# A change to a kernel

A Trainium2 kernel in raw Bass. Each change is traced through the code before it is run; then its result is given, and at the end why.

## The inputs

From the reference program:

~~~python
D_MODEL = 2048
BATCH = 1
SEQ = 256
DEPTH = 1
MIX_WIDTH = D_MODEL // 2
N_BRANCHES = 3
EPS = 1e-6
CHUNK = 128
GM_WIDTH = MIX_WIDTH
GM_GROUP_CH = 128
GM_GROUPS = GM_WIDTH // GM_GROUP_CH
S5_WIDTH = MIX_WIDTH
S5_GROUP_CH = 16
S5_GROUPS = S5_WIDTH // S5_GROUP_CH
S5_STATE = 64
DT_MIN = 1e-3
DT_MAX = 1e-1
SB_WIDTH = MIX_WIDTH
SB_HEAD_DIM = 128
SB_HEADS = SB_WIDTH // SB_HEAD_DIM
SB_BLOCK = 128
PROJ_COLS = 2 * GM_WIDTH + S5_WIDTH + 3 * SB_WIDTH + N_BRANCHES * D_MODEL
D_FF = 4 * D_MODEL
CHUNK_2 = 64
D_A = 768
K_A = 31
POOL_WINDOWS = (2, 4, 8, 16)
N_POOL_GROUPS = 4
POOL_GROUP = 128
D_B = N_POOL_GROUPS * POOL_GROUP
D_C = 768
K_C = 3
D_IN = 2 * D_A + D_B + 3 * D_C
N_BRANCH = 3
D_FF_2 = 4 * D_MODEL
_first_inputs = second_inputs
_narrow_inputs = second_inputs
_drawn_inputs = setup_inputs
def setup_inputs(seed=0):
    out = dict(first_inputs(seed))
    for name, value in second_inputs(seed + 1).items():
        if name != "x":
            out[name + "_2"] = value
    return out
def setup_inputs(seed=0):
    import zlib
    import numpy as np
    out = dict(_drawn_inputs(seed))
    spreads = {}
    factors = {'gm_norm_g': 3.339,
     's5_lambda_re': 64.0,
     's5_lambda_im': 30.184,
     's5_log_dt': 30.168,
     's5_b_re': 42.136,
     's5_b_im': 42.216,
     's5_c_re': 41.984,
     's5_c_im': 41.72,
     's5_b_glu': 29.852}
    for name, (base, spread) in spreads.items():
        noise = np.random.default_rng([zlib.crc32(name.encode()), seed]).standard_normal(out[name].shape)
        drawn = base * np.exp(spread * noise) if base else spread * noise
        out[name] = __import__('jax').numpy.asarray(drawn.astype(out[name].dtype))
    for name, factor in factors.items():
        out[name] = (out[name] * factor).astype(out[name].dtype)
    return out
~~~

## The kernel

This version passes the check below. Parts that the changes do not touch are left out, as marked.

~~~python
from contextlib import ExitStack
import numpy as np
import concourse.bass as bass
from concourse import mybir
F32 = mybir.dt.float32
F32R = mybir.dt.float32r
ALU = mybir.AluOpType
ACT = mybir.ActivationFunctionType
P = 128
D = 2048
L = 256
EPS = 1e-6
# ... lines 13 to 19 left out
NVEC = 118
V_N1, V_N2, V_MIX, V_MLP, V_GB, V_LG, V_LB, V_DB, V_PS, V_FIN, V_SD = 0, 16, 32, 48, 64, 72, 78, 84, 90, 94, 110
# ... lines 22 to 35 left out
def build(nc, a, out):
    ctx = ExitStack()
    def sem(name):
        return ctx.enter_context(nc.semaphore(name))
    def sb(name, shape, dt=F32, to=ctx):
        n = int(np.prod(shape[1:]))
        whole = -(-n // 32) * 32
        t = to.enter_context(nc.sbuf_tensor(name, [P, whole], dt))
        names = "abc"[:len(shape) - 1]
        return t[:, 0:n].rearrange(f"p ({' '.join(names)}) -> p {' '.join(names)}", **dict(zip(names, shape[1:])))
# ... lines 46 to 106 left out
    def last(*name):
        return UE[B[name]]
# ... lines 109 to 111 left out
    raw = [sem(f"raw{i}_landed") for i in range(NRAW)]
    hi, lo, mm = sem("unit_hi"), sem("unit_lo"), sem("unit_matmul")
    acc = [sem(f"acc{i}_evicted") for i in range(2)]
    full = [sem(f"tb{i}_full") for i in range(4)]
    free = [sem(f"tb{i}_free") for i in range(4)]
    ld = {n: sem("ld_" + n) for n in ("vec", "s5p", "cst", "s5b", "s5bt", "gmg", "gw", "s5c", "dw", "bgl", "x", "fg", "bglu2", "pm",
                                      "wgrp", "fg2")}
    ld_xt = [sem(f"ld_xt{k}") for k in range(8)]
    ld_x0 = [sem(f"ld_x0_{k}") for k in range(8)]
# ... lines 121 to 127 stand in the diff
    gx_done, powers, c_done, ws_done = sem("gain_x2"), sem("s5_powers"), sem("s5_c"), sem("gm_tril")
    ca_done, ab_done = sem("s5_ca"), sem("s5_ab")
    scan, ug_done = sem("s5_scan"), sem("s5_gelu")
    vn_done, sig, mgv = sem("gm_v_norm"), sem("gate_sigmoid"), sem("merged")
# ... lines 132 to 139 stand in the diff
    pool_hi = sem("pool_hi")
    x5_done, y_out, y_out_a = sem("final_gain"), sem("final_out"), sem("final_out_scalar")
    X = sb("X", [P, 2, D])
    XTH, XTL = sb("XTH", [P, 16, L], F32R), sb("XTL", [P, 16, L], F32R)
# ... lines 144 to 147 left out
    BS = sb("BS", [P, 2, 1024], to=pre)
    ABT = sb("ABT", [P, 2, 8, P], to=pre)
    pre.close()
    YAH, YAL = sb("YAH", [P, 8, L], F32R), sb("YAL", [P, 8, L], F32R)
    CST = sb("CST", [P, 5 * P])
    VEC = sb("VEC", [P, NVEC])
# ... lines 154 to 162 left out
    TB = [ctx.enter_context(nc.psum_tensor(f"TB{i}", [P, 512], F32)) for i in range(4)]
# ... lines 164 to 175 left out
    gain_x2 = stat(16)
# ... lines 177 to 212 left out
    CTV, CAV = ([t[:, i, :].rearrange("p (j c) -> p j c", c=32) for i in range(2)] for t in (CT, CA_))
    m1 = ExitStack()
# ... lines 215 to 221 stand in the diff
    MG = sb("MG", [P, 2, D], to=two)
    ZA = MG[:, :, :].rearrange("p a n -> p (a n)")[:, 0:3072].rearrange("p (a n) -> p a n", a=2)
    ZB = MG[:, :, :].rearrange("p a n -> p (a n)")[:, 3072:4096].rearrange("p (a n) -> p a n", a=2)
    ZCb = sb("ZCb", [P, 2 * 2304], to=two)
    ZC = ZCb[:, :].rearrange("p (a n) -> p a n", a=2)
    SG2 = ZCb[:, 0:2 * D].rearrange("p (a n) -> p a n", a=2)
    UA = sb("UA", [P, 6, 30 + L], to=two)
# ... lines 229 to 234 left out
    WG = sb("WG", [P, 4, P], to=two)
    WGC = sb("WGC", [P, 6, L], to=two)
    two.close()
    BG = VT[:, :, :].rearrange("p a n -> p (a n)")
    FG = ZCb[:, 0:D]
    m2 = ExitStack()
# ... lines 241 to 247 stand in the diff
    def banks(task, n, of):
        for i in range(n):
            b = of[i % len(of)]
            used[b] += 1
            TBU[task, i] = (b, used[b])
    banks("ab", 4, (0, 1, 2, 3))
# ... lines 254 to 258 left out
    banks("gm1", 4, (2, 3))
    for n in range(4):
        banks(("y", n), 1, (n,))
    banks("glu", 4, (0, 1, 2, 3))
    banks("at_t", 8, (0, 1, 2, 3))
    for hg in range(2):
# ... lines 265 to 290 stand in the diff
    at("x_norm", 10, 5)
    at("s5_mat", 14, 8)
# ... lines 293 to 324 left out
    for g, c in GATES:
        shut = 1 if c == 3 else 2
        at_front(("gate", g), last(g, c) + shut)
        at_front(("sigm", g), last(g, c) + shut + 1)
    for br in ("ba", "bc", "bb", "b2b", "b2c", "b2a"):
        for c in range(4):
# ... lines 331 to 353 stand in the diff
        at(("ev", "za"), max(last("za", c), last("o1", 7, 3) + 11))
    at(("ev", "za"), 560)
# ... lines 356 to 375 left out
    def evicted(e, *name):
        b = B[name]
        e.wait_ge(acc[b % 2], b // 2 + 1)
    def multiplied(e, *name):
        e.wait_ge(mm, last(*name) + 1)
    def filled(e, *use):
        b, n = TBU[use]
        e.wait_ge(full[b], n)
        return TB[b]
    def emptied(e, *use):
        b, n = TBU[use]
        e.wait_ge(free[b], n)
    def freed(ins, *use):
# ... lines 389 to 394 stand in the diff
            stream(u, lambda: [next(live[t], None) for t in before[u] if t in live])
            for t in behind[u]:
# ... lines 397 to 400 left out
    def _(e):
        e.dma_start(VEC[:, :], a["vecs"]).then_inc(ld["vec"], 16)
# ... lines 403 to 413 left out
        for u in range(NU):
            if u < len(early):
                dst, src, landed = early[u]
                e.dma_start(dst, src).then_inc(landed, 16)
            for n, (g, c) in enumerate(GATES):
                if u == first(g, c) + 6:
                    if n >= 2:
                        evicted(e, *GATES[n - 2])
# ... lines 422 to 424 left out
            if u == 132:
                for k in range(4):
# ... lines 427 to 434 stand in the diff
                e.dma_start(FG, row(a["final_g"], D)).then_inc(ld["fg"], 16)
                e.dma_start(BG, row(a["b_glu_2"][0], 1536)).then_inc(ld["bglu2"], 16)
# ... lines 437 to 455 stand in the diff
                e.wait_ge(lo, u - NRAW + 1)
            e.dma_start(RAW[u % NRAW][:, :, 0:n], w[2 * i * P:(2 * i + 2) * P, c0:c0 + n].rearrange("(t p) n -> p t n", p=P)
                        ).then_inc(raw[u % NRAW], 16)
        for c in range(2):
            for half in range(2):
# ... lines 461 to 464 left out
                e.dma_start(o[half, :, 1024 * c:1024 * c + 1024], X[:, half, 1024 * c:1024 * c + 1024]).then_inc(stored, 16)
        e.wait_ge(stored, 64)
    @blk.tensor
    def _(e):
        def bank(*use):
            b, n = TBU[use]
            if n > 1:
                e.wait_ge(free[b], n - 1)
            return TB[b], full[b]
        def transposes(t, src, n=2):
            for m in range(n):
                for half in range(2):
                    ins = e.transpose(t[:, m * L + half * P:m * L + half * P + P], src(m, half), IDENT)
            return ins
        def operands(b, i):
# ... lines 480 to 485 left out
            if kind == "b2b" and name[1] == 0:
                emptied(e, "wg", i)
            if kind in ("glu", "bb", "b2c", "b2a") and name[1] == 0:
                e.wait_ge(put_lo, PUT0[{"glu": "gt", "bb": "yb", "b2c": "yc2", "b2a": "ya2"}[kind]] + i + 1)
            if kind in ("ba", "glu", "bc", "bb", "b2b", "b2c", "b2a"):
# ... lines 491 to 504 stand in the diff
            if u == NU:
                return
# ... lines 507 to 509 left out
            xh, xl = operands(b, i)
# ... lines 511 to 521 left out
        def ut():
# ... lines 523 to 525 left out
            for k in range(4):
                t, done = bank("ut", k)
                transposes(t, lambda m, half: XIN[:, half, (2 * k + m) * P:(2 * k + m) * P + P]).then_inc(done, 1)
            yield
        def ab():
            e.wait_ge(ab_done, 2)
            e.wait_ge(ld["cst"], 16)
            for k in range(4):
                t, done = bank("ab", k)
# ... lines 535 to 537 left out
                ins.then_inc(done, 1)
                if k % 2:
                    yield
        def s5_bu(r):
# ... lines 542 to 546 left out
            to = [bank(("bu", r), i) for i in range(4)]
            for qq in range(2):
                q = 2 * r + qq
                for ri in range(2):
                    for k in range(2):
                        for i in range(4):
# ... lines 553 to 555 left out
                            if qq and ri and k:
                                ins.then_inc(to[i][1], 1)
            yield
        def k0():
            e.wait_ge(c_done, 6)
            t, done = bank("k0", 0)
# ... lines 562 to 567 left out
            ins.then_inc(done, 1)
            yield
        def s5_y(n):
# ... lines 571 to 574 left out
            t, done = bank(("y", n), 0)
# ... lines 576 to 593 left out
            ins.then_inc(done, 1)
            yield
        def gm(c):
            for half in range(2):
# ... lines 598 to 600 left out
                t, done = bank(f"gm{c}", half)
# ... lines 602 to 604 left out
                ins.then_inc(done, 1)
                yield
            for k in range(2):
                if k == 0:
                    emptied(e, f"gm{c}", 1)
                t, done = bank(f"gm{c}", 2 + k)
                transposes(t, lambda m, half: UG[c][:, half, (2 * k + m) * P:(2 * k + m) * P + P]).then_inc(done, 1)
                yield
        def glu_gate():
            for k in range(4):
                if k == 0:
                    e.wait_ge(glu_sig, 2)
                t, done = bank("glu", k)
                transposes(t, lambda m, half: SG[:, half, (2 * k + m) * P:(2 * k + m) * P + P]).then_inc(done, 1)
                yield
        def at_turn():
            for n in range(8):
                src, h = 1024 * (n // 4), 2 * (n % 4)
# ... lines 623 to 625 left out
                t, done = bank("at_t", n)
                transposes(t, lambda m, half: QKV[:, half, src + (h + m) * P:src + (h + m) * P + P]).then_inc(done, 1)
                yield
        def at_scores(hg):
            emptied(e, "at_t", 7)
            for hh in range(4):
                h = 4 * hg + hh
                t, done = bank(("at_z", hg), hh)
                e.matmul(t[:, 0:L], KT[:, h, 0:P], QT[:, h, :], start=True, stop=True)
                e.matmul(t[:, L:HW], KT[:, h, P:L], QT[:, h, P:L], start=True, stop=True).then_inc(done, 1)
            yield
        def at_after(hg):
            e.wait_ge(at_k, 2 * hg + 2)
            for hh in range(4):
                sp = SPb[:, hh * HW:hh * HW + HW]
                t, done = bank(("at_c", hg), hh)
# ... lines 642 to 644 left out
                e.matmul(t[:, L:HW], TRI, sp[:, L:HW], start=True, stop=True).then_inc(done, 1)
            yield
        def at_out(hg):
            e.wait_ge(at_e, hg + 1)
            for hp in range(2):
                t, done = bank(("at_o", hg), hp)
                for m in range(2):
# ... lines 652 to 655 left out
                    e.matmul(t[:, m * L + P:m * L + L], QKV[:, 0, vc:vc + P], w[:, P:L], start=True, stop=False)
# ... lines 657 to 675 stand in the diff
                    ready()
                t, done = bank(task, k)
                transposes(t, lambda m, half: src[:, half, (2 * k + m) * P:(2 * k + m) * P + P]).then_inc(done, 1)
                yield
        def conv_back():
            e.wait_ge(ca_tap, 31 * 6)
            for half in range(2):
                for q, (c0, n) in enumerate(((0, 4), (4, 2))):
                    t, done = bank("ca", 2 * half + q)
                    for m in range(n):
                        ins = e.transpose(t[:, m * P:m * P + P], CA[:, c0 + m, half * P:half * P + P], IDENT)
                    ins.then_inc(done, 1)
                yield
        def pool_means():
            evicted(e, "zb", 0)
            e.wait_ge(ld["pm"], 16)
            for g in range(0, 4, 2):
                t, done = bank("pm", g // 2)
# ... lines 694 to 697 left out
                ins.then_inc(done, 1)
                yield
        def pool_groups():
# ... lines 701 to 703 left out
            for g in range(0, 4, 2):
                t, done = bank("wg", g // 2)
                for m in range(2):
                    ins = e.matmul(t[:, m * L:m * L + L], WG[:, g + m, :], PT[:, g + m, :], start=True, stop=True)
                ins.then_inc(done, 1)
                yield
        tasks = {"ab": ab, "ut": ut, "k0": k0, "gm0": lambda: gm(0), "gm1": lambda: gm(1), "glu_gate": glu_gate, "at_t": at_turn,
# ... lines 711 to 716 left out
        for n in range(4):
            tasks["bu", n] = lambda n=n: s5_bu(n)
            tasks["y", n] = lambda n=n: s5_y(n)
        for hg in range(2):
# ... lines 721 to 728 stand in the diff
        def cut(u):
# ... lines 730 to 734 left out
            e.activation(WH[u % NSPL][:, :, 0:n], RAW[u % NRAW][:, :, 0:n], ACT.Copy).then_inc(hi, 1)
# ... lines 736 to 754 left out
        def pair(t, n=2):
            return t[:, 0:n * L].rearrange("p (m t) -> p m t", m=n)
        def x_split():
            e.wait_ge(ld["vec"], 16)
            for s in range(8):
                e.wait_ge(ld_xt[s], 16)
                for k in (2 * s, 2 * s + 1):
                    e.activation(XTH[:, k, :], XST[:, k, :], ACT.Copy, scale=VEC[:, V_N1 + k:V_N1 + k + 1]).then_inc(x_hi, 1)
# ... lines 763 to 838 left out
        def gm_turn(c):
            yield
            yield
            for k in range(2):
                t = filled(e, f"gm{c}", 2 + k)
                kk = 4 * c + 2 * k
                e.activation(YAH[:, kk:kk + 2, :], pair(t), ACT.Copy).then_inc(ya_hi, 1)
                yield
        def place(task, src, n):
            for k in range(0, n, 2):
                e.activation(YAH[:, k:k + 2, :], src[:, k:k + 2, :], ACT.Copy).then_inc(put_hi, 1)
# ... lines 850 to 878 left out
        def at_soft(hg):
# ... lines 880 to 883 left out
            e.activation(SPb, SPb, ACT.Exp, scale=-1.0).then_inc(at_s, 1)
# ... lines 885 to 891 left out
        def at_out(hg):
            if hg == 0:
                multiplied(e, "glu", 1)
            for hp in range(2):
                t = filled(e, ("at_o", hg), hp)
                k = 4 * hg + 2 * hp
                e.activation(YAH[:, k:k + 2, :], pair(t), ACT.Copy).then_inc(ya_hi, 1)
# ... lines 899 to 903 left out
        def sigmoid(g, SGx):
            cs = [c for h, c in GATES if h == g]
            for c in cs:
                evicted(e, g, c)
# ... lines 908 to 926 stand in the diff
                evicted(e, w, c)
                squares(X, r, c)
# ... lines 929 to 932 left out
        def hidden_out(tag, r):
            for j in range(8):
                for b in range(2):
                    hb, bl = HB[tag][b], B["h" + tag, j, b]
# ... lines 937 to 961 stand in the diff
                yield
            for c in range(4):
                evicted(e, "o" + tag, 7, c)
                squares(X, r, c)
# ... lines 966 to 1004 left out
        def zc_out():
            e.wait_ge(xf_done, 2)
            for c in range(5):
# ... lines 1008 to 1011 left out
                for half in range(2):
                    ins = e.activation(ZC[:, half, 512 * c:512 * c + n], ACC[:, 2 * (b % 2) + half, 0:n], ACT.Copy,
                                       scale=R23[:, half:half + 1])
# ... lines 1015 to 1041 left out
        def place_a():
            e.wait_ge(va_done, 3)
            multiplied(e, "b2c", 3)
            yield from place("ya2", CA, 6)
        tasks = {"x_split": x_split, "x_norm": x_norm, "s5_par": s5_par, "ab": ab, "ut": ut, "k0": k0, "v_norm": v_norm, "s5_gelu": s5_gelu, "gt": gt,
                 ("ev", "s5in"): lambda: scaled_out("s5in", 2, lambda half, c: XIN[:, half, 512 * c:512 * c + 512], ACT.Copy, R_X0),
# ... lines 1048 to 1058 stand in the diff
                 ("ev", "h1"): lambda: hidden_out("1", R_1), ("ev", "h2"): lambda: hidden_out("2", R_4),
                 ("ev", "o1"): lambda: o_squares("1", R_2), ("ev", "o2"): lambda: o_squares("2", R_5),
# ... lines 1061 to 1064 left out
        def qkv_out():
            for n in range(4):
                emptied(e, ("y", n), 0)
            yield from scaled_out("qkv", 6, lambda half, c: QKV[:, half, 512 * c:512 * c + 512], ACT.Copy, R_X0)
        for n in range(4):
            tasks["bu", n] = lambda n=n: s5_bu(n)
        for hg in range(2):
            for name, make in (("at_z", at_scores), ("at_s", at_soft), ("at_e", at_exp), ("at_o", at_out)):
# ... lines 1073 to 1080 stand in the diff
        e.wait_ge(rooted, rooted_at(R_5))
        e.wait_ge(x5_done, 4)
        e.activation(X[:, 1, 0:1024], X[:, 1, 0:1024], ACT.Copy, scale=RS[R_5][:, 1:2]).then_inc(y_out_a, 1)
    @blk.vector
    def _(e):
        def cut(u):
# ... lines 1087 to 1090 left out
            e.tensor_tensor(l, r, h, ALU.subtract).then_inc(lo, 1)
# ... lines 1092 to 1099 left out
        def root_sum(r):
            e.wait_ge(squared, SQUARED[r])
            e.tensor_reduce(TOT[r], SUMS[r], mybir.AxisListType.X, ALU.add).then_inc(rooted, 1)
# ... lines 1103 to 1107 left out
        def pair(t, n=2):
            return t[:, 0:n * L].rearrange("p (m t) -> p m t", m=n)
        def x_split():
            for k in range(16):
                e.wait_ge(x_hi, k + 1)
                e.scalar_tensor_tensor(out=XTL[:, k, :], in0=XST[:, k, :], scalar=VEC[:, V_N1 + k:V_N1 + k + 1], in1=XTH[:, k, :],
                                       op0=ALU.mult, op1=ALU.subtract).then_inc(x_lo, 1)
# ... lines 1115 to 1183 left out
        def s5_mat():
# ... lines 1185 to 1217 left out
            br, bi = (BS[:, k, :].rearrange("p (j c) -> p j c", c=32) for k in range(2))
# ... lines 1219 to 1304 left out
        def s5_y(n):
            t = filled(e, ("y", n), 0)
            for m in range(2):
                q = 2 * n + m
                for k in range(2):
                    u = UT[:, q, :].rearrange("p (c i k) -> p k c i", i=8, k=2)[:, k]
                    y = t[:, m * L + k * P:m * L + k * P + P].rearrange("p (i c) -> p c i", i=8)
                    ins = e.scalar_tensor_tensor(out=u, in0=u, scalar=VEC[:, V_SD + q:V_SD + q + 1], in1=y, op0=ALU.mult, op1=ALU.add)
# ... lines 1313 to 1324 left out
        def gm(c):
            evicted(e, "u", c)
            for half in range(2):
                t = filled(e, f"gm{c}", half)
                for g in range(4):
                    ug = UG[c][:, half, g * P:g * P + P]
                    ins = e.scalar_tensor_tensor(out=ug, in0=t[:, g * P:g * P + P], scalar=VEC[:, V_GB + 4 * c + g:V_GB + 4 * c + g + 1],
# ... lines 1332 to 1334 left out
            for k in range(2):
                kk = 4 * c + 2 * k
                low_part(YAL[:, kk:kk + 2, :], YAH[:, kk:kk + 2, :], ya_hi, YA0[f"gm{c}"] + k + 1, f"gm{c}", 2 + k)
                yield
        def low_part(dst, h, copied, n, *use):
            t = TB[TBU[use][0]]
            e.wait_ge(copied, n)
            freed(e.tensor_tensor(dst, pair(t), h, ALU.subtract), *use)
        def place(task, src, n):
            for k in range(0, n, 2):
                e.wait_ge(put_hi, PUT0[task] + k // 2 + 1)
                e.tensor_tensor(YAL[:, k:k + 2, :], src[:, k:k + 2, :], YAH[:, k:k + 2, :], ALU.subtract).then_inc(put_lo, 1)
                yield
        def glu_out():
            e.wait_ge(ld["bgl"], 16)
            for c in range(2):
                b = B["glu", c]
                multiplied(e, "glu", c)
                for half in range(2):
                    ins = e.tensor_tensor(SG[:, half, 512 * c:512 * c + 512], ACC[:, 2 * (b % 2) + half, :],
# ... lines 1355 to 1387 left out
        def gate_out(g, SGx, rs):
            for c in [c for h, c in GATES if h == g]:
# ... lines 1390 to 1398 left out
                if g == "g2a":
                    e.wait_ge(mgv, 8 + c + 1)
                e.wait_ge(ld_gb[n % 2], 16 * (n // 2 + 1))
                multiplied(e, g, c)
                for half in range(2):
                    ins = e.scalar_tensor_tensor(out=SGx[:, half, 512 * c:512 * c + 512], in0=ACC[:, 2 * (b % 2) + half, :],
# ... lines 1405 to 1420 left out
        def branch_next(br, g, SGx, M, merged):
            for c in range(4):
                b, cs = B[br, c], slice(512 * c, 512 * c + 512)
                e.wait_ge(sig, GN[g, c] + 1)
                multiplied(e, br, c)
                e.tensor_tensor(SGx[:, :, cs], ACC[:, 2 * (b % 2):2 * (b % 2) + 2, :], SGx[:, :, cs], ALU.mult
                                ).then_inc(acc[b % 2], 1)
                evicted(e, br, c)
                if merged % 8:
# ... lines 1430 to 1447 stand in the diff
            multiplied(e, *name)
            e.tensor_tensor(xv, xv, ACC[:, 2 * (b % 2):2 * (b % 2) + 2, :], ALU.add).then_inc(acc[b % 2], 1)
        def res_out(w):
            if w == "wo1":
# ... lines 1452 to 1459 left out
        def o_out(tag):
            for j in range(8):
                for c in range(4):
                    residual(("o" + tag, j, c), c)
                    if tag == "2" and j == 7 and c < 2:
                        e.wait_ge(squared, SQUARED[R_4] + 2 * c + 2)
                        evicted(e, "o2", 7, c)
                        if c == 0:
                            e.wait_ge(ld["fg2"], 16)
                        cs = slice(512 * c, 512 * c + 512)
# ... lines 1470 to 1502 stand in the diff
            yield
            for _ in range(4):
# ... lines 1505 to 1510 left out
        def za_out():
            e.wait_ge(ld["bglu2"], 16)
            e.wait_ge(r23_done, 1)
            for c in range(3):
                b = B["za", c]
                multiplied(e, "za", c)
                for half in range(2):
                    ins = e.scalar_tensor_tensor(out=ZA[:, half, 512 * c:512 * c + 512], in0=ACC[:, 2 * (b % 2) + half, :],
# ... lines 1519 to 1602 left out
        def pool_groups():
            for n in range(2):
                e.wait_ge(pool_hi, 2 * n + 2)
                t = TB[TBU["wg", n][0]]
                for m in range(2):
                    g = 2 * n + m
                    ins = e.scalar_tensor_tensor(out=YAL[:, g, :], in0=t[:, m * L:m * L + L], scalar=VEC[:, V_PS + g:V_PS + g + 1],
# ... lines 1610 to 1612 left out
        tasks = {"x_split": x_split, "x_norm": x_norm, "s5_par": s5_par, "s5_mat": s5_mat, "s5_out": s5_out, "scan": s5_scan, "v_norm": v_norm,
                 "gm0": lambda: gm(0), "gm1": lambda: gm(1), "gt": lambda: place("gt", UT, 8), ("ev", "glu"): glu_out,
                 "glu_gate": glu_gate, "yb": lambda: place("yb", UT, 8),
                 ("branch", "ba"): lambda: branch_first("ba", "ga", SGA, X),
                 ("branch", "bc"): lambda: branch_next("bc", "gc", SG, X, 0),
                 ("branch", "bb"): lambda: branch_next("bb", "gb", SGA, X, 4),
# ... lines 1619 to 1627 stand in the diff
                 "block1_end": block1_end, ("ev", "za"): za_out, ("ev", "zc"): zc_out, "cc": conv_c_out, "taps": taps, "ln": norm, "lg": gain_back, "taps_c": taps_c,
                 "wg": pool_groups, "place_c": lambda: place("yc2", GBT, 6), "place_a": lambda: place("ya2", CA, 6)}
        for n in range(4):
            tasks["y", n] = lambda n=n: s5_y(n)
        for hg in range(2):
            for name, make in (("at_s", at_soft), ("at_c", at_weights), ("at_o", at_out)):
                tasks[name, hg] = lambda hg=hg, make=make: make(hg)
# ... lines 1635 to 1643 stand in the diff
        e.wait_ge(rooted, rooted_at(R_5))
        e.wait_ge(x5_done, 4)
        r5 = RS[R_5]
        e.tensor_scalar(X[:, 0, 0:1024], X[:, 0, 0:1024], r5[:, 0:1], None, ALU.mult, ALU.bypass).then_inc(y_out, 1)
        for half in range(2):
# ... lines 1649 to 1652 left out
    def _(e):
        def stream(u, front):
            front()
        def gm_tril():
            e.wait_ge(ld["gw"], 32)
            e.affine_select(out=WS, in_=WS, compare_op=ALU.is_ge, fill=0.0, base=0, pattern=[[0, 8], [1, P]],
                            channel_multiplier=-1).then_inc(ws_done, 1)
# ... lines 1660 to 1665 stand in the diff
        tasks = {"gm_tril": gm_tril, "block1_end": pad}
        run(e, stream, tasks)
# ... lines 1668 to 1713 left out
~~~

## The check

Each version is built for the chip and then run in the instruction-level simulator with its race detector on. The run must end, and the outputs must be finite and agree with the reference within bounds. A version can fail by a data race, a semaphore race, a deadlock, NaN or inf, wrong values, a read of memory that it has not written, or a refusal by the build. The simulator fills memory that was never written with NaN and refuses most reads of bytes that still belong to an earlier tile.

## Change 1, to the kernel above

~~~diff
--- before.py
+++ after.py
@@ -121,7 +121,7 @@
     ld_gb = [sem(f"ld_gate_bias{i}") for i in range(2)]
     stored = sem("stored")
     x_hi, x_lo = sem("x_hi"), sem("x_lo")
-    tx_hi, ya_hi, yb_hi = sem("xt_hi"), sem("ya_hi"), sem("yb_hi")
+    ya_hi = sem("ya_hi")
     put_hi, put_lo = sem("placed_hi"), sem("placed_lo")
     squared, rooted, root_sqrt = sem("squared"), sem("root_vector"), sem("root_sqrt")
     par_v, par_a = sem("s5_par_vector"), sem("s5_par_scalar")
@@ -132,8 +132,8 @@
     glu_sig = sem("glu_sigmoid")
     at_s, at_m, at_k, at_e = sem("at_soft"), sem("at_softplus"), sem("at_mask"), sem("at_exp")
     hid, xf_done, r23_done = sem("hidden_squared"), sem("block1_final"), sem("block2_rms")
-    hid_turned, hid_hi, hid_lo = sem("hidden_turned"), sem("hidden_hi"), sem("hidden_lo")
-    ld_hid = sem("ld_hidden")
+    turned, turn_hi, turn_lo = sem("turned"), sem("turned_hi"), sem("turned_lo")
+    moved = [sem(f"turned_moved{i}") for i in range(2)]
     za_sig, ua_prod, pads = sem("glu2_sigmoid"), sem("glu2_product"), sem("pads")
     ca_tap, bn, bn_sqrt, ln_done, lg_sig, va_done = (sem("ca_" + n) for n in ("tap", "stats", "sqrt", "norm", "sigmoid", "silu"))
     zc_prod, cc_tap, vc_done = sem("cc_product"), sem("cc_tap"), sem("cc_out")
@@ -215,7 +215,8 @@
     YB, HB, XB, HT, YT = {}, {}, {}, {}, {}
     YB["1"] = sb("YBH1", [P, 8, L], F32R, m1), sb("YBL1", [P, 8, L], F32R, m1)
     HB["1"] = [sb(f"HB{i}1", [P, 2, 512], F32, m1) for i in range(2)]
-    HT["1"], YT["1"] = sb("HT1", [P, 2, 4, P], F32, m1), sb("YT1", [P, 8, P], F32, m1)
+    HT["1"] = [sb(f"HT{i}1", [P, 4, 2, P], F32, m1) for i in range(2)]
+    YT["1"] = [sb(f"YT{i}1", [P, 8, P], F32, m1) for i in range(2)]
     XB["1"] = sb("XBH1", [P, 16, L], F32R, m1), sb("XBL1", [P, 16, L], F32R, m1)
     m1.close()
     two = ExitStack()
@@ -241,7 +242,8 @@
     FG2 = sb("FG2", [P, D], F32, m2)
     YB["2"] = sb("YBH2", [P, 8, L], F32R, m2), sb("YBL2", [P, 8, L], F32R, m2)
     HB["2"] = [sb(f"HB{i}2", [P, 2, 512], F32, m2) for i in range(2)]
-    HT["2"], YT["2"] = sb("HT2", [P, 2, 4, P], F32, m2), sb("YT2", [P, 8, P], F32, m2)
+    HT["2"] = [sb(f"HT{i}2", [P, 4, 2, P], F32, m2) for i in range(2)]
+    YT["2"] = [sb(f"YT{i}2", [P, 8, P], F32, m2) for i in range(2)]
     XB["2"] = sb("XBH2", [P, 16, L], F32R, m2), sb("XBL2", [P, 16, L], F32R, m2)
     m2.close()
     TBU, used = {}, [0] * 4
@@ -265,26 +267,33 @@
         banks(("at_z", hg), 4, (0, 1, 2, 3))
         banks(("at_c", hg), 4, (0, 1, 2, 3))
         banks(("at_o", hg), 2, (0, 1))
-    for task in ("m1", "x1"):
-        banks(task, 8, (0, 1, 2, 3))
-    banks("x2", 8, (0, 1, 2, 3))
     banks("ua", 3, (0, 1))
     for task, n in (("gbt", 3), ("pc", 3), ("pm", 2), ("wg", 2)):
         banks(task, n, (2, 3))
     banks("ca", 4, (0, 1))
     banks("lg", 3, (0, 1))
-    for task in ("m2", "x3"):
-        banks(task, 8, (0, 1, 2, 3))
     YA0 = {"gm0": 0, "gm1": 2, ("at_o", 0): 4, ("at_o", 1): 6}
-    HN = {(tag, j, b): 16 * n + 2 * j + b for n, tag in enumerate("12") for j in range(8) for b in range(2)}
-    TX0 = {"m1": 0, "x1": 8, "x2": 16, "m2": 24, "x3": 32}
+    TURNS = []
+    for tag, br in (("1", "bb"), ("2", "b2a")):
+        TURNS += [("m" + tag, c) for c in range(4)]
+        TURNS += [("x1" if tag == "1" else "x3", c) for c in range(4)]
+        TURNS += [("h" + tag, j, b) for j in range(8) for b in range(2)]
+        TURNS += [("x2", c) for c in range(4) if tag == "1"]
+    TN = {name: n for n, name in enumerate(TURNS)}
+    TBUF = [("1" if n < TN["m2", 0] else "2", n % 2) for n in range(len(TURNS))]
+    TURNED_AT = {}
     PUT0 = {"gt": 0, "yb": 4, "yc2": 8, "ya2": 11}
     before, behind = [[] for _ in range(NU + 1)], [[] for _ in range(NU + 1)]
+    HN = {(tag, j, b): 16 * n + 2 * j + b for n, tag in enumerate("12") for j in range(8) for b in range(2)}
     def at(task, unit, steps=1, pace=1.0):
         for i in range(steps):
             behind[unit + int(i / pace)].append(task)
     def at_front(task, unit):
         before[unit].append(task)
+    def turn_at(name, unit, split):
+        at("turn", unit)
+        TURNED_AT[name] = unit
+        at("split", unit + split)
     at_front("x_split", 0)
     at("x_split", 0, 7)
     at("s5_par", 7, 3)
@@ -331,23 +340,22 @@
             at_front(("branch", br), last(br, c) + (1 if (br, c) in (("bb", 3), ("b2a", 3)) else 2))
     for tag, br, w in (("m1", "bb", "wo1"), ("m2", "b2a", "wo2")):
         for c in range(4):
-            at(("turn", tag), last(br, c) + 3, 2)
+            turn_at(("m" + tag[1], c), last(br, c) + (1 if c == 3 else 2), 3 if c == 3 else 5)
         for c in range(4):
             at(("res", w), last(w, c))
     for tag, w in (("x1", "wo1"), ("x3", "wo2")):
         for c in range(4):
-            at(("turn", tag), last(w, c) + 2, 2)
+            turn_at((tag, c), last(w, c), 3 if c == 3 else 5)
         at(("root", tag), last(w, 3))
     for tag in ("1", "2"):
         for j in range(8):
             for b in range(2):
                 at(("ev", "h" + tag), last("h" + tag, j, b))
-                at(("hid_turn", tag), last("h" + tag, j, b) + 1)
-                at(("hid_split", tag), last("h" + tag, j, b) + 8)
+                turn_at(("h" + tag, j, b), last("h" + tag, j, b) + 1, 9)
             for c in range(4):
                 at(("ev", "o" + tag), last("o" + tag, j, c))
     for c in range(4):
-        at(("turn", "x2"), last("o1", 7, c) + 2, 2)
+        turn_at(("x2", c), last("o1", 7, c), 3 if c == 3 else 5)
     at(("root", "x2"), last("o1", 7, 3))
     at("block1_end", last("o1", 7, 3) + 4, 6)
     for c in range(3):
@@ -389,6 +397,13 @@
         ins.then_inc(free[TBU[use][0]], 1)
     def by_tokens(y):
         return y.rearrange("p k (t i) -> p t k i", t=8)
+    GAIN = {"x1": VEC[:, V_N2:V_N2 + 16], "x2": gain_x2, "x3": VEC[:, V_MLP:V_MLP + 16]}
+    TURN_TO = {"m1": (XTH, XTL), "x1": XB["1"], "x2": (XTH, XTL), "m2": (XTH, XTL), "x3": XB["2"]}
+    def turn_to(task, at_):
+        if task[0] == "h":
+            j, b = at_
+            return [y[:, 4 * b:4 * b + 4, :] for y in (YB[task[1]] if j % 2 else (YAH, YAL))]
+        return [x[:, 4 * at_[0]:4 * at_[0] + 4, :] for x in TURN_TO[task]]
     def run(e, stream, tasks):
         live = {name: make() for name, make in tasks.items()}
         for u in range(NU + 1):
@@ -427,8 +442,7 @@
                     emptied(e, ("y", k), 0)
                 e.dma_start(BGL[:, :], row(a["s5_b_glu"][0], 1024)).then_inc(ld["bgl"], 16)
             if u == first("wo1", 0) + 10:
-                filled(e, "m1", 6)
-                filled(e, "m1", 7)
+                e.wait_ge(turned, TN["m1", 3] + 1)
                 e.dma_start(X[:, :, :], x0).then_inc(ld["x"], 16)
             if u == first("za", 0) + 6:
                 multiplied(e, "o1", 7, 3)
@@ -437,19 +451,18 @@
                 e.dma_start(PM[:, :, :, :], a["pmat"]).then_inc(ld["pm"], 16)
                 e.dma_start(WG[:, :, :], a["w_pool_grp_2"][0].rearrange("g c d -> c g d")).then_inc(ld["wgrp"], 16)
             if u == first("h2", 0, 0) + 10:
-                filled(e, "m2", 7)
+                e.wait_ge(turned, TN["m2", 3] + 1)
                 e.wait_ge(mgv, 16)
                 e.dma_start(FG2[:, :], row(a["g_final_2"], D)).then_inc(ld["fg2"], 16)
-            for tag, j, q in HN:
-                if u == last("h" + tag, j, q) + 9:
-                    hn = HN[tag, j, q]
-                    e.wait_ge(hid_turned, hn + 1)
-                    if hn > 0:
-                        e.wait_ge(hid_lo, hn)
+            for tn, name in enumerate(TURNS):
+                if u == TURNED_AT[name] + 8:
+                    e.wait_ge(turned, tn + 1)
+                    if tn >= 2:
+                        e.wait_ge(turn_lo, 2 * tn - 2)
+                    tag, q = TBUF[tn]
                     for t in range(4):
-                        for g in range(4):
-                            e.dma_start(YT[tag][32 * g:32 * g + 32, :, :].rearrange("p (h t) n -> p h t n", h=2)[:, :, t, :],
-                                        HT[tag][32 * t:32 * t + 32, :, g, :]).then_inc(ld_hid, 16)
+                        e.dma_start(YT[tag][q].rearrange("p (h t) n -> p h t n", h=2)[:, :, t, :],
+                                    HT[tag][q][32 * t:32 * t + 32, :, :, :]).then_inc(moved[q], 16)
             b, i = units[u]
             w, nk, c0, n = plan[b]
             if u >= NRAW:
@@ -491,14 +504,14 @@
                 return YAH, YAL
             if kind in ("o1", "o2"):
                 j, tag = name[1], kind[1]
-                if name[2] == 0 and i % 2 == 0:
-                    e.wait_ge(hid_lo, HN[tag, j, i // 2] + 1)
+                if name[2] == 0:
+                    e.wait_ge(turn_lo, 2 * TN["h" + tag, j, i // 2] + i % 2 + 1)
                 return YB[tag] if j % 2 else (YAH, YAL)
             if b == 0:
                 e.wait_ge(x_lo, 2 * i + 2)
             for block_, task in ((("wo1", 0), "m1"), (("h1", 0, 0), "x1"), (("za", 0), "x2"), (("wo2", 0), "m2"), (("h2", 0, 0), "x3")):
                 if name == block_:
-                    emptied(e, task, i)
+                    e.wait_ge(turn_lo, 2 * TN[task, i // 2] + i % 2 + 1)
             return XB[kind[1]] if kind in ("h1", "h2") else (XTH, XTL)
         def stream(u, front):
             front()
@@ -657,19 +670,6 @@
                     ins = e.matmul(t[:, m * L + P:m * L + L], QKV[:, 1, vc:vc + P], w[:, L:HW], start=False, stop=True)
                 ins.then_inc(done, 1)
             yield
-        def turn(task, src):
-            for n in range(8):
-                c, k = n // 2, 2 * (n % 2)
-                if n % 2 == 0:
-                    if task == "m1":
-                        e.wait_ge(mgv, 4 + c + 1)
-                    elif task == "m2":
-                        e.wait_ge(mgv, 12 + c + 1)
-                    else:
-                        evicted(e, *{"x1": ("wo1", c), "x2": ("o1", 7, c), "x3": ("wo2", c)}[task])
-                t, done = bank(task, n)
-                transposes(t, lambda m, half: src[:, half, 512 * c + (k + m) * P:512 * c + (k + m) * P + P]).then_inc(done, 1)
-                yield
         def plain_turn(task, src, ready):
             for k in range(3):
                 if k == 0:
@@ -721,8 +721,6 @@
             tasks["at_z", hg] = lambda hg=hg: at_scores(hg)
             tasks["at_c", hg] = lambda hg=hg: at_after(hg)
             tasks["at_o", hg] = lambda hg=hg: at_out(hg)
-        for task, src in (("m1", X), ("x1", X), ("x2", X), ("m2", MG), ("x3", X)):
-            tasks["turn", task] = lambda task=task, src=src: turn(task, src)
         run(e, stream, tasks)
     @blk.scalar
     def _(e):
@@ -908,19 +906,33 @@
                 sg = SGx[:, :, 512 * c:512 * c + 512]
                 e.activation(sg, sg, ACT.Sigmoid).then_inc(sig, 1)
                 yield
-        def turn(task, ready, gain, to=XTH):
-            for n in range(8):
-                if n == 0:
-                    ready()
+        def split():
+            for tn, (task, *at_) in enumerate(TURNS):
+                tag, q = TBUF[tn]
+                src = YT[tag][q].rearrange("p t (k i) -> p t k i", k=4)
+                if task[0] == "h":
+                    j, b = at_
+                    if j >= 2:
+                        multiplied(e, "o" + task[1], j - 2, 3)
+                    elif j == 0:
+                        multiplied(e, *{"1": ("bb", 3), "2": ("b2a", 3)}[task[1]])
+                elif at_[0] == 0:
+                    if task in ("x1", "x3"):
+                        e.wait_ge(mgv, {"x1": 8, "x3": 16}[task])
+                    else:
+                        multiplied(e, *{"m1": ("gb", 3), "x2": ("wo1", 3), "m2": ("g2a", 3)}[task])
                     if task == "x2":
                         e.wait_ge(gx_done, 1)
-                t = filled(e, task, n)
-                if gain is None:
-                    e.activation(to[:, 2 * n:2 * n + 2, :], pair(t), ACT.Copy).then_inc(tx_hi, 1)
+                e.wait_ge(moved[q], 64 * (tn // 2 + 1))
+                if task in GAIN:
+                    for k in range(4):
+                        kk = 4 * at_[0] + k
+                        ins = e.activation(TURN_TO[task][0][:, kk, :].rearrange("p (t i) -> p t i", t=8), src[:, :, k, :], ACT.Copy,
+                                           scale=GAIN[task][:, kk:kk + 1])
+                        if k % 2:
+                            ins.then_inc(turn_hi, 1)
                 else:
-                    for m in range(2):
-                        ins = e.activation(to[:, 2 * n + m, :], t[:, m * L:m * L + L], ACT.Copy, scale=gain[:, 2 * n + m:2 * n + m + 1])
-                    ins.then_inc(tx_hi, 1)
+                    e.activation(by_tokens(turn_to(task, at_)[0]), src, ACT.Copy).then_inc(turn_hi, 2)
                 yield
         def res_squares(w, r):
             for c in range(4):
@@ -937,25 +949,13 @@
                     if j + b == 0:
                         e.wait_ge(rooted, rooted_at(r))
                     if j > 0:
-                        e.wait_ge(hid_turned, HN[tag, j - 1, b] + 1)
+                        e.wait_ge(turned, TN["h" + tag, j - 1, b] + 1)
                     multiplied(e, "h" + tag, j, b)
                     for half in range(2):
                         ins = e.activation(hb[:, half, :], ACC[:, 2 * (bl % 2) + half, :], ACT.Relu, scale=RS[r][:, half:half + 1])
                     ins.then_inc(acc[bl % 2], 1)
                     evicted(e, "h" + tag, j, b)
                     e.activation(hb[:, :, :], hb[:, :, :], ACT.Square).then_inc(hid, 1)
-                    yield
-        def hidden_split(tag):
-            for j in range(8):
-                for b in range(2):
-                    hn, yh = HN[tag, j, b], YB[tag][0] if j % 2 else YAH
-                    if j >= 2:
-                        multiplied(e, "o" + tag, j - 2, 3)
-                    elif j == 0:
-                        multiplied(e, *{"1": ("bb", 3), "2": ("b2a", 3)}[tag])
-                    e.wait_ge(ld_hid, 256 * (hn + 1))
-                    e.activation(by_tokens(yh[:, 4 * b:4 * b + 4, :]), YT[tag].rearrange("p t (k i) -> p t k i", k=4),
-                                 ACT.Copy).then_inc(hid_hi, 1)
                     yield
         def o_squares(tag, r):
             for n in range(28):
@@ -1048,11 +1048,7 @@
                  ("ev", "v"): v_out, ("ev", "u"): u_out,
                  ("ev", "qkv"): lambda: qkv_out(), ("ev", "glu"): glu_out,
                  "gm0": lambda: gm_turn(0), "gm1": lambda: gm_turn(1), "at_t": at_turn, "yb": yb,
-                 ("turn", "m1"): lambda: turn("m1", lambda: multiplied(e, "gb", 3), None),
-                 ("turn", "x1"): lambda: turn("x1", lambda: e.wait_ge(mgv, 8), VEC[:, V_N2:V_N2 + 16], XB["1"][0]),
-                 ("turn", "x2"): lambda: turn("x2", lambda: multiplied(e, "wo1", 3), gain_x2),
-                 ("turn", "m2"): lambda: turn("m2", lambda: multiplied(e, "g2a", 3), None),
-                 ("turn", "x3"): lambda: turn("x3", lambda: e.wait_ge(mgv, 16), VEC[:, V_MLP:V_MLP + 16], XB["2"][0]),
+                 "split": split,
                  ("res", "wo1"): lambda: res_squares("wo1", R_1), ("res", "wo2"): lambda: res_squares("wo2", R_4),
                  ("root", "x1"): lambda: root_after(R_1), ("root", "x2"): lambda: root_after(R_2),
                  ("root", "x3"): lambda: root_after(R_4),
@@ -1073,8 +1069,6 @@
                 tasks[name, hg] = lambda hg=hg, make=make: make(hg)
         for g, SGx in (("ga", SGA), ("gb", SGA), ("gc", SG), ("g2b", SG2), ("g2c", SG2), ("g2a", SG2)):
             tasks["sigm", g] = lambda g=g, SGx=SGx: sigmoid(g, SGx)
-        for tag in ("1", "2"):
-            tasks["hid_split", tag] = lambda tag=tag: hidden_split(tag)
         run(e, stream, tasks)
         e.wait_ge(rooted, 3 * R_5 + 2)
         e.activation(TOT[R_5], TOT[R_5], ACT.Sqrt).then_inc(root_sqrt, 1)
@@ -1430,18 +1424,44 @@
                     e.wait_ge(mgv, merged - 4 + c + 1)
                 e.tensor_tensor(M[:, :, cs], M[:, :, cs], SGx[:, :, cs], ALU.add).then_inc(mgv, 1)
                 yield
-        def turn(task, gain, to=(XTH, XTL)):
-            for n in range(8):
-                if gain is None:
-                    low_part(to[1][:, 2 * n:2 * n + 2, :], to[0][:, 2 * n:2 * n + 2, :], tx_hi, TX0[task] + n + 1, task, n)
+        def turn():
+            for tn, (task, *at_) in enumerate(TURNS):
+                tag, q = TBUF[tn]
+                if task[0] == "h":
+                    j, b = at_
+                    e.wait_ge(hid, HN[task[1], j, b] + 1)
+                    src = HB[task[1]][b]
                 else:
-                    t = TB[TBU[task, n][0]]
-                    e.wait_ge(tx_hi, TX0[task] + n + 1)
-                    for m in range(2):
-                        k = 2 * n + m
-                        ins = e.scalar_tensor_tensor(out=to[1][:, k, :], in0=t[:, m * L:m * L + L], scalar=gain[:, k:k + 1],
-                                                     in1=to[0][:, k, :], op0=ALU.mult, op1=ALU.subtract)
-                    freed(ins, task, n)
+                    c = at_[0]
+                    src = (MG if task == "m2" else X)[:, :, 512 * c:512 * c + 512]
+                    if task[0] == "m":
+                        e.wait_ge(mgv, {"m1": 4, "m2": 12}[task] + c + 1)
+                    else:
+                        evicted(e, *{"x1": ("wo1", c), "x2": ("o1", 7, c), "x3": ("wo2", c)}[task])
+                if tn >= 2:
+                    e.wait_ge(moved[q], 64 * (tn // 2))
+                for half in range(2):
+                    ins = e.transpose(HT[tag][q][:, :, half, :].rearrange("p g (k i) -> p k g i", k=4),
+                                      src[:, half, :].rearrange("p (k j g) -> p k g j", k=4, g=4))
+                ins.then_inc(turned, 1)
+                yield
+        def split():
+            for tn, (task, *at_) in enumerate(TURNS):
+                tag, q = TBUF[tn]
+                src = YT[tag][q].rearrange("p t (k i) -> p t k i", k=4)
+                if task in GAIN:
+                    for k in range(4):
+                        kk = 4 * at_[0] + k
+                        xh, xl = (x[:, kk, :].rearrange("p (t i) -> p t i", t=8) for x in TURN_TO[task])
+                        e.wait_ge(turn_hi, 2 * tn + k // 2 + 1)
+                        ins = e.scalar_tensor_tensor(out=xl, in0=src[:, :, k, :], scalar=GAIN[task][:, kk:kk + 1], in1=xh,
+                                                     op0=ALU.mult, op1=ALU.subtract)
+                        if k % 2:
+                            ins.then_inc(turn_lo, 1)
+                else:
+                    yh, yl = turn_to(task, at_)
+                    e.wait_ge(turn_hi, 2 * tn + 2)
+                    e.tensor_tensor(by_tokens(yl), src, by_tokens(yh), ALU.subtract).then_inc(turn_lo, 2)
                 yield
         def residual(name, c):
             b, xv = B[name], X[:, :, 512 * c:512 * c + 512]
@@ -1470,33 +1490,10 @@
                         for half in range(2):
                             e.tensor_tensor(X[:, half, cs], X[:, half, cs], FG2[:, cs], ALU.mult).then_inc(x5_done, 1)
                     yield
-        def hidden_turn(tag):
-            for j in range(8):
-                for b in range(2):
-                    hn = HN[tag, j, b]
-                    e.wait_ge(hid, hn + 1)
-                    if hn > 0:
-                        e.wait_ge(ld_hid, 256 * hn)
-                    for half in range(2):
-                        ins = e.transpose(HT[tag][:, half, :, :].rearrange("p g (k i) -> p k g i", k=4),
-                                          HB[tag][b][:, half, :].rearrange("p (k g i) -> p k g i", k=4, g=4))
-                    ins.then_inc(hid_turned, 1)
-                    yield
-        def hidden_split(tag):
-            for j in range(8):
-                for b in range(2):
-                    hn = HN[tag, j, b]
-                    yh, yl = YB[tag] if j % 2 else (YAH, YAL)
-                    s = slice(4 * b, 4 * b + 4)
-                    e.wait_ge(hid_hi, hn + 1)
-                    e.tensor_tensor(by_tokens(yl[:, s, :]), YT[tag].rearrange("p t (k i) -> p t k i", k=4), by_tokens(yh[:, s, :]),
-                                    ALU.subtract).then_inc(hid_lo, 1)
-                    yield
         def block1_end():
             e.wait_ge(ld["fg"], 16)
             e.wait_ge(rooted, rooted_at(R_2))
-            filled(e, "x2", 6)
-            filled(e, "x2", 7)
+            e.wait_ge(turned, TN["x2", 3] + 1)
             for half in range(2):
                 e.scalar_tensor_tensor(out=X[:, half, :], in0=X[:, half, :], scalar=RS[R_2][:, half:half + 1], in1=FG,
                                        op0=ALU.mult, op1=ALU.mult).then_inc(xf_done, 1)
@@ -1619,9 +1616,7 @@
                  ("branch", "b2b"): lambda: branch_first("b2b", "g2b", SG2, MG),
                  ("branch", "b2c"): lambda: branch_next("b2c", "g2c", SG2, MG, 8),
                  ("branch", "b2a"): lambda: branch_next("b2a", "g2a", SG2, MG, 12),
-                 ("turn", "m1"): lambda: turn("m1", None), ("turn", "x1"): lambda: turn("x1", VEC[:, V_N2:V_N2 + 16], XB["1"]),
-                 ("turn", "x2"): lambda: turn("x2", gain_x2), ("turn", "m2"): lambda: turn("m2", None),
-                 ("turn", "x3"): lambda: turn("x3", VEC[:, V_MLP:V_MLP + 16], XB["2"]),
+                 "turn": turn, "split": split,
                  ("res", "wo1"): lambda: res_out("wo1"), ("res", "wo2"): lambda: res_out("wo2"),
                  ("root", "x1"): lambda: root_after(R_1), ("root", "x2"): lambda: root_after(R_2), ("root", "x3"): lambda: root_after(R_4),
                  ("ev", "o1"): lambda: o_out("1"), ("ev", "o2"): lambda: o_out("2"),
@@ -1635,9 +1630,6 @@
         for g, SGx, rs in (("ga", SGA, RS[R_X0]), ("gb", SGA, RS[R_X0]), ("gc", SG, RS[R_X0]), ("g2b", SG2, R23), ("g2c", SG2, R23),
                            ("g2a", SG2, R23)):
             tasks["gate", g] = lambda g=g, SGx=SGx, rs=rs: gate_out(g, SGx, rs)
-        for tag in ("1", "2"):
-            tasks["hid_split", tag] = lambda tag=tag: hidden_split(tag)
-            tasks["hid_turn", tag] = lambda tag=tag: hidden_turn(tag)
         run(e, stream, tasks)
         root_sum(R_5)
         root_end(R_5)
@@ -1660,6 +1652,7 @@
             yield
         def pad():
             multiplied(e, "o1", 7, 3)
+            e.wait_ge(turn_lo, 2 * TN["x2", 3] + 2)
             e.memset(UA[:, :, 0:30], 0.0).then_inc(pads, 1)
             e.memset(PC[:, :, 0:2], 0.0).then_inc(pads, 1)
             yield
~~~

### Trace

1. Hunks in order.
- Semaphores: `tx_hi`, `yb_hi` go. `hid_turned/hi/lo` and `ld_hid` become `turned`, `turn_hi`, `turn_lo`, `moved[0..1]`.
- `HT`, `YT` become two buffers per block, 4096 B each per partition; HT's layout is now (g, half, n).
- The PSUM banks of m1, x1, x2, m2, x3 go. `TURNS`, `TN`, `TBUF`, `turn_at` arrive.
- Schedule: turns and splits get new units.
- `GAIN`, `TURN_TO`, `turn_to` are added.
- Sync: X, FG2 and moving DMAs wait on `turned`; four DMAs per turn.
- PE: operands wait `turn_lo`; PE transposes go.
- ScalarE and VectorE: one `split` each; VectorE gets one `turn`. `block1_end` waits `turned`.
- GpSimd: `pad` also waits for x2's `turn_lo`.

2. Is the data map right? The source view `"p (k j g) -> p k g j"` takes column 128k+4j+g. The 32x32 block transpose puts token 32t+i of half h at HT partition 32t+j, element (g, h, 32k+i). The DMA source `HT[32t:32t+32]` is walked as (j,g,h,n), 32·4·2·128 = 32768 elements. The destination is (p,h,n), 128·2·128 = 32768. Walked in order, p = 4j+g, and YT block 4h+t receives it. So YT[p] holds column 128k+p, token 128h+32t+i. `by_tokens` wants (t of 8, k, i): it matches. Checked at j=31, g=3: p=127.

3. Is that DMA legal? Source partitions come from dim 0 (32), with g, h, n inside the row; destination dim 0 is 128 partitions, with h stepping four rows of 128 elements. No later dimension steps partitions, which meets the Trainium skill's DMA rules. The two sides have different ranks (4 and 3) with equal counts; the printed lines show no shape comparison. A doubt remains there only about the builder.

4. Counts. TURNS: block 1 is 4+4+16+4 = 28, so TN["m2",0]=28 (q=0); block 2 is 24; total 52. Each turn adds 4·16 = 64 to `moved[q]`. tn=0 waits 64, tn=2 waits 128, tn=51 waits 64·26 = 1664. Four DMAs share a semaphore, but the wait is for all of them. Could the next group fill in early? Group tn+2 is issued only after `turn_lo >= 2*tn+2`, which follows the split that waited `moved[q]`. That closes it.

5. Reuse. HT[q] at tn: `wait_ge(moved[q], 64*(tn//2))`; tn=2 gives 64, the reads by tn=0. YT[q] at tn: `turn_lo >= 2*tn-2`, for tn=2 value 2, tn=0's low split; that split followed `turn_hi`, so ScalarE's read is done too. Middle, tn=28: moved[0] ≥ 896 = 64·14, turn_lo ≥ 54. Last, tn=51: turn_lo ≥ 100.

6. Split counts. The plain form increments by 2; the gain form increments by 1 at k=1 and k=3. PE for i=0..7 waits 2·TN+i%2+1. For gain, i=1 asks +2, columns k=2,3. For plain, i=0 asks +1, met by the increment of 2. VectorE gain k=0,1 waits 2tn+1, k=2,3 waits 2tn+2. The `o` blocks ask 2·TN+i%2+1 with i//2 = b. Every count agrees. Is an increment of 2 on compute allowed? The Trainium skill's overview says compute semaphores increment by 1; its hang notes show only completion `++`. No printed refusal of 2 exists; this stays a small build risk.

7. Program order. m1,c is turned at last(bb,c)+2 in `behind`, after the branch in `before` (c=3: +1 and +1). x1 turns are appended after `res`; x2 after `ev o1`. Splits: x2 turns are 4 units apart (units 0,4,8,12), splits 5,9,13,15. x1: 0,8,16,24 gives 5,13,21,27. h splits are at +9. TURNS order is kept throughout.

8. Can split block before its DMA is issued? The DMA is at T+8, the split as early as T+3. To reach T+8, sync needs `lo` for units through T+7−NRAW, so cuts up to T+3 suffice from NRAW=4. NRAW is in lines left out. Before x2,3's moves (L+8) sync stands at first("za")+6 = L+7 on `multiplied(o1,7,3)`, which needs only PE at L. Sync's wait for turn_lo of tn−2 reaches VectorE unit T at worst (m2), with weights issued through T+7. No cycle is visible.

9. Removed waits. Deleted PSUM frees had no other users, and `banks` renumbers at build. `m1`'s wait for gb,3, x1's mgv 8, x2's wo1,3 and gx_done, m2's g2a,3, x3's mgv 16, and h's o(j−2) all reappear in ScalarE `split`. X: the reload waits `turned` ≥ TN["m1",3]+1; `block1_end` rewrites X on VectorE after the same engine's x2 transposes. HB[b]: ScalarE waits turned of h(j−1,b).

10. Aliases, block 1 to two. m1 offsets: YB 0–16K, HB 16–24K, HT 24–32K, YT 32–40K, XB 40–72K. If `two` has m1's base: MG 0–16384, ZCb to 34816, UA to 41728. x2 now uses HT1/YT1 late. FG is ZCb's first 8192 B, ending at 24576, where HT1 starts: no overlap. ZC lies over HT1, but a zc product exists only after PE waited for all x2 `turn_lo`. UA lies over YT1; `pad` has `wait_ge(turn_lo, 2 * TN["x2", 3] + 2)`. That closes the most dangerous one.

11. Two to m2: FG2 0–8K, YB2 to 24K, HB2 to 32K, HT2 32–40K, YT2 40–48K. During b2a, MG (0–16K) and SG2 (16384–32768) are live; HT2 starts exactly at 32768. UA and the buffers behind it fed b2a's operands, complete before mgv 13. FG2 over MG waits `turned` m2,3 and mgv 16.

12. Same question for m1 turns during bb, over mixer buffers: their allocations are left out, so whether SGA overlaps HT1/YT1 cannot be traced. Space grows 8 KiB for m1 and m2; the total cannot be formed.

13. Operands. The VectorE transposes are fp32 SBUF to SBUF with innermost runs of 32, the source stepping 4 elements. `gain[:, kk:kk+1]` is a [P,1] scalar. Both are legal by what is printed.

14. Weighing: layout, counts, reuse and ordering close. The riskiest new access is x2's late use of YT1 under UA, closed by `pad`'s new wait. Left over are the unseen mixer aliases, the DMA rank difference and the increment of 2. The forecast is a pass, with a data race from the hidden alias as the main alternative.

Verdict before the run: it passes the check (chance of passing: 71 in 100).

### Result

The version passed the check. It also gave the right result on a Trainium2 chip.

## Why change 1 passed

A near version failed with a data race:

~~~text
RaceCondition: Single-core race (core 0)
WRITE(UA) without proper synchronization with prior op WRITE(YT01) that updates turned_moved0 to 848, but this WRITE only waited on turned_moved0 >= 832. The prior op is SDMA packets on HWDGE queue of SP (qSPDynamicHW) engines 0,1,2,3,4,5,6,7,8,9,10,11,12,13,14,15 (#688 on engine 0).
Prior Instruction I-1344 :  SP DMACopy wait:S[turned_lo]>=50 out=[dt.float32@YT01_set:[[1024, 128], [512, 2], [1, 128]]] in=[dt.float32@HT01_set:[[1024, 32], [128, 8], [1, 128]]] queue=qSPDynamicHW mode=Copy oob_is_err=True cce_op=AluOpType.bypass single_packet=False ant_dge_precooked=False  update:S[turned_moved0]+=16
[cut]
~~~

From that version to this one:

~~~diff
--- before.py
+++ after.py
@@ -1653,4 +1653,5 @@
         def pad():
             multiplied(e, "o1", 7, 3)
+            e.wait_ge(turn_lo, 2 * TN["x2", 3] + 2)
             e.memset(UA[:, :, 0:30], 0.0).then_inc(pads, 1)
             e.memset(PC[:, :, 0:2], 0.0).then_inc(pads, 1)
~~~

The riskiest place is the tail of block 1. `YT["1"]` shares bytes with `UA`; the message confirms this by reporting a write to UA against a write to YT01. The x2 turns now pass through YT1, while `pad` on GpSimd clears `UA[:, :, 0:30]`. PE finishing `("o1", 7, 3)` does not imply that all of those moves have landed.

The x2 turns are numbers 24 to 27. The message's DMA waits `turned_lo` >= 50, which is 2·26−2, and raises `turned_moved0` to 848 = 64·13+16. It is therefore the first of the four moves of turn 26, `("x2", 2)`. Without the added line the memset was ordered only to 832, the thirteen earlier groups.

The passing version adds `e.wait_ge(turn_lo, 2 * TN["x2", 3] + 2)`, a wait for 56. VectorE adds the last increment after `turn_hi`. ScalarE's splits of turns 26 and 27 first waited for 896 on `moved[0]` and on `moved[1]`. So every x2 move has landed and both engines have read YT1 before the memset. The deciding rule comes from the message: the write to UA must be ordered after the DMA that raises `turned_moved0` to 848, and a wait for 832 does not cover it. The Trainium skill's DMA page agrees that only the full increment shows landed data.

The trace in hindsight. The forecast was right. Step 10 decided it: it placed UA over YT1 and closed the access with the wait in `pad`, which is the exact line the near version lacks. 

Recounted: 52 turns, 64 per group, 1664 at the last, `turn_lo` 54 at turn 28 and 100 at turn 51 all hold. The result settles the doubts of steps 3 and 6: the builder took the DMA with sides of different rank and the increments of 2, and the chip run was right. It also clears the mixer aliases and the space left open in step 12.

Steps 10 and 11 assumed equal pool bases, and step 8 rested on the unprinted NRAW. The message confirms only the UA and YT1 overlap.

To carry over. When a change sends more data through a staging buffer late in its life, find the first writer of the tensor that reuses those bytes, on every engine. Check that it waits for a count implying the last DMA landed and its readers finished, not merely for an older matmul.
